# Even column split of the 576 tokens in the query projection, expert dot products and expert sum

A Trainium2 kernel in raw Bass, reviewed for correctness before it was run.

## The reference

~~~python
import math
import jax, jax.numpy as jnp
from jax import lax
import numpy as np
D_MODEL = 1024
BATCH = 1
SEQ = 512
DEPTH = 1
DEC_BATCH = 8
DEC_SEQ = 8
PAST_LEN = 4096
PAGE_SIZE = 128
MIX_WIDTH = D_MODEL
ML_WIDTH = MIX_WIDTH // 2
ML_HEADS = 4
ML_HD = ML_WIDTH // ML_HEADS
ML_CHUNK = 64
CONV_W = 4
RW_WIDTH = MIX_WIDTH - ML_WIDTH
RW_HD = 64
RW_HEADS = RW_WIDTH // RW_HD
DECAY_LORA = 64
AAA_LORA = 64
GATE_LORA = 128
PEER_HEADS = 8
N_KEYS = 128
N_EXPERTS = N_KEYS * N_KEYS
PEER_QDIM = 256
PEER_TOPK = 16
PEER_BLOCK = 128
NORM_EPS = 1e-6
ML_NORM_EPS = 1e-6
GN_EPS = RW_HD * 1e-5
M_INIT = -1e30
ML_COLS = 4 * ML_WIDTH + 2 * ML_HEADS
RW_COLS = 3 * RW_WIDTH + DECAY_LORA + AAA_LORA + GATE_LORA
IN_COLS = ML_COLS + RW_COLS
kernel_name = 'hymba_mlstm_rwkv7_peer_step'
def rmsnorm(x, g):
    xf = x.astype(jnp.float32)
    y = xf * lax.rsqrt(jnp.mean(xf * xf, axis=-1, keepdims=True) + NORM_EPS)
    return (y * g.astype(jnp.float32)).astype(x.dtype)
def head_norm(y, g, eps):
    mu = jnp.mean(y, axis=-1, keepdims=True)
    var = jnp.mean(jnp.square(y - mu), axis=-1, keepdims=True)
    y = (y - mu) * lax.rsqrt(var + eps)
    return y.reshape(y.shape[:2] + (-1,)) * g
def mlstm_chunkwise(q, k, v, ig, lf, C0, n0, m0):
    B, H, T, DH = q.shape
    L = math.gcd(T, ML_CHUNK)
    nc = T // L
    to_chunks = lambda a: jnp.moveaxis(a.reshape((B, H, nc, L) + a.shape[3:]), 2, 0)
    causal = jnp.tril(jnp.ones((L, L), dtype=bool))
    def chunk_step(carry, inp):
        C, n, m = carry
        qc, kc, vc, ic, fc = inp
        b = jnp.cumsum(fc, axis=-1)
        log_d = jnp.where(causal, b[..., :, None] - b[..., None, :] + ic[..., None, :], -jnp.inf)
        log_inter = b + m[..., None]
        m_t = jnp.maximum(log_inter, jnp.max(log_d, axis=-1))
        d = jnp.exp(log_d - m_t[..., None])
        s_inter = jnp.exp(log_inter - m_t)
        qk = jnp.einsum('bhtd,bhsd->bhts', qc, kc) * d
        num = s_inter[..., None] * jnp.einsum('bhtd,bhde->bhte', qc, C) + jnp.einsum('bhts,bhse->bhte', qk, vc)
        den = s_inter * jnp.einsum('bhtd,bhd->bht', qc, n) + jnp.sum(qk, axis=-1)
        h = num / jnp.maximum(jnp.abs(den), jnp.exp(-m_t))[..., None]
        m_new = m_t[..., -1]
        s_state = jnp.exp(b[..., -1] + m - m_new)
        w_chunk = jnp.exp(b[..., -1:] - b + ic - m_new[..., None])
        C_new = s_state[..., None, None] * C + jnp.einsum('bhs,bhsd,bhse->bhde', w_chunk, kc, vc)
        n_new = s_state[..., None] * n + jnp.einsum('bhs,bhsd->bhd', w_chunk, kc)
        return (C_new, n_new, m_new), h
    (C1, n1, m1), hs = lax.scan(chunk_step, (C0, n0, m0), tuple(to_chunks(a) for a in (q, k, v, ig, lf)))
    h = jnp.moveaxis(hs, 0, 2).reshape(B, H, T, DH)
    return h, C1, n1, m1
def mlstm_mixer(cols, conv0, C0, n0, m0, conv_w, conv_b, b_i, b_f, norm_g):
    B, T, _ = cols.shape
    qk_raw = cols[..., :2 * ML_WIDTH]
    v = cols[..., 2 * ML_WIDTH:3 * ML_WIDTH]
    o = cols[..., 3 * ML_WIDTH:4 * ML_WIDTH]
    ig = cols[..., 4 * ML_WIDTH:4 * ML_WIDTH + ML_HEADS] + b_i
    fg = cols[..., 4 * ML_WIDTH + ML_HEADS:] + b_f
    ext = jnp.concatenate([conv0, qk_raw], axis=1)
    qk = conv_b + sum(ext[:, j:j + T] * conv_w[j] for j in range(CONV_W))
    qk = jax.nn.silu(qk)
    heads = lambda a: a.reshape(B, T, ML_HEADS, ML_HD).transpose(0, 2, 1, 3)
    q = heads(qk[..., :ML_WIDTH])
    k = heads(qk[..., ML_WIDTH:]) * (ML_HD ** -0.5)
    h, C1, n1, m1 = mlstm_chunkwise(q, k, heads(v), ig.transpose(0, 2, 1),
                                    jax.nn.log_sigmoid(fg).transpose(0, 2, 1), C0, n0, m0)
    h = head_norm(h.transpose(0, 2, 1, 3), norm_g, ML_NORM_EPS) * jax.nn.sigmoid(o)
    return h, C1, n1, m1, ext[:, T:]
def rwkv7_mixer(cols, shift0, S0, mu, w0, w2, a0, a2, g2, k_k, k_a, r_k, gn_g, gn_b):
    B, T, _ = cols.shape
    W = RW_WIDTH
    prev = jnp.concatenate([shift0[:, None, :], cols[:, :-1]], axis=1)
    xs = cols + (prev - cols) * mu
    r, k, v = xs[..., :W], xs[..., W:2 * W], xs[..., 2 * W:3 * W]
    wd = xs[..., 3 * W:3 * W + DECAY_LORA]
    ad = xs[..., 3 * W + DECAY_LORA:3 * W + DECAY_LORA + AAA_LORA]
    gd = xs[..., 3 * W + DECAY_LORA + AAA_LORA:]
    w_log = -jax.nn.softplus(-(w0 + jnp.tanh(wd) @ w2)) - 0.5
    decay = jnp.exp(-jnp.exp(w_log))
    a = jax.nn.sigmoid(a0 + ad @ a2)
    g = jax.nn.sigmoid(gd) @ g2
    kk = k * k_k
    k = k * (1.0 + (a - 1.0) * k_a)
    heads = lambda t: t.reshape(B, T, RW_HEADS, RW_HD)
    r, k, v, kk, a, decay = map(heads, (r, k, v, kk, a, decay))
    kk = kk / jnp.maximum(jnp.linalg.norm(kk, axis=-1, keepdims=True), 1e-12)
    def step(S, inp):
        rt, wt, kt, vt, kkt, at = inp
        sa = jnp.einsum('bhvk,bhk->bhv', S, -kkt)
        S = S * wt[:, :, None, :] + sa[..., None] * (kkt * at)[:, :, None, :] + vt[..., None] * kt[:, :, None, :]
        return S, jnp.einsum('bhvk,bhk->bhv', S, rt)
    S1, ys = lax.scan(step, S0, tuple(jnp.swapaxes(t, 0, 1) for t in (r, decay, k, v, kk, a)))
    y = head_norm(jnp.swapaxes(ys, 0, 1), gn_g, GN_EPS) + gn_b
    y = y + (jnp.sum(r * k * r_k, axis=-1, keepdims=True) * v).reshape(B, T, W)
    return y * g, S1, cols[:, -1]
def peer(h, w_q, sub_keys, u_emb, v_emb):
    B, T, D = h.shape
    n = B * T
    n_blocks = -(-n // PEER_BLOCK)
    flat = jnp.pad(h.reshape(n, D), ((0, n_blocks * PEER_BLOCK - n), (0, 0))).reshape(n_blocks, PEER_BLOCK, D)
    def block(xb):
        q = (xb @ w_q).astype(jnp.float32).reshape(PEER_BLOCK, PEER_HEADS, 2, PEER_QDIM // 2)
        s = jnp.einsum('bhpd,hpkd->bhpk', q, sub_keys.astype(jnp.float32))
        sv, si = lax.top_k(s, PEER_TOPK)
        cand = (sv[:, :, 0, :, None] + sv[:, :, 1, None, :]).reshape(PEER_BLOCK, PEER_HEADS, PEER_TOPK * PEER_TOPK)
        cv, ci = lax.top_k(cand, PEER_TOPK)
        i1 = jnp.take_along_axis(si[:, :, 0], ci // PEER_TOPK, axis=-1)
        i2 = jnp.take_along_axis(si[:, :, 1], ci % PEER_TOPK, axis=-1)
        idx = i1 * N_KEYS + i2
        gate = jax.nn.softmax(cv, axis=-1)
        act = jax.nn.gelu(jnp.einsum('bhkd,bd->bhk', u_emb[idx], xb).astype(jnp.float32), approximate=False)
        return jnp.einsum('bhk,bhkd->bd', (gate * act).astype(v_emb.dtype), v_emb[idx])
    out = lax.map(block, flat)
    return out.reshape(-1, D)[:n].reshape(B, T, D).astype(h.dtype)
def hybrid_layer(x, C0, n0, m0, conv0, S0, shift0,
                 norm_mix_g, w_in, ml_conv_w, ml_conv_b, ml_b_i, ml_b_f, ml_norm_g,
                 rw_mu, rw_w0, rw_w2, rw_a0, rw_a2, rw_g2, rw_k_k, rw_k_a, rw_r_k, rw_gn_g, rw_gn_b,
                 w_out, norm_ffn_g, peer_w_q, peer_sub_keys, peer_u, peer_v):
    f32 = jnp.float32
    cols = (rmsnorm(x, norm_mix_g) @ w_in).astype(f32)
    ml_out, C1, n1, m1, conv1 = mlstm_mixer(cols[..., :ML_COLS], conv0.astype(f32), C0.astype(f32),
                                            n0.astype(f32), m0.astype(f32), ml_conv_w, ml_conv_b,
                                            ml_b_i, ml_b_f, ml_norm_g)
    rw_out, S1, shift1 = rwkv7_mixer(cols[..., ML_COLS:], shift0.astype(f32), S0.astype(f32), rw_mu,
                                     rw_w0, rw_w2, rw_a0, rw_a2, rw_g2, rw_k_k, rw_k_a, rw_r_k,
                                     rw_gn_g, rw_gn_b)
    mix = jnp.concatenate([ml_out, rw_out], axis=-1).astype(x.dtype)
    x = x + mix @ w_out
    x = x + peer(rmsnorm(x, norm_ffn_g), peer_w_q, peer_sub_keys, peer_u, peer_v)
    return x, (C1, n1, m1, conv1, S1, shift1)
def trunk(x, states, layer_weights, norm_final_g):
    new = [[] for _ in states]
    for l in range(DEPTH):
        lw = [w[l] for w in layer_weights]
        x, st = hybrid_layer(x, *[s[l] for s in states], *lw)
        for lst, s_new, s_old in zip(new, st, states):
            lst.append(s_new.astype(s_old.dtype))
    return rmsnorm(x, norm_final_g), [jnp.stack(lst) for lst in new]
def setup_inputs(seed: int = 0) -> dict:
    key = jax.random.key(seed)
    ks = iter(jax.random.split(key, 40))
    nrm = lambda shape, scale: scale * jax.random.normal(next(ks), shape, jnp.float32)
    unif = lambda shape, lo, hi: jax.random.uniform(next(ks), shape, jnp.float32, lo, hi)
    L = DEPTH
    return {
        'x_prompt': nrm((BATCH, SEQ, D_MODEL), 1.0),
        'x_sample': nrm((DEC_BATCH, DEC_SEQ, D_MODEL), 1.0),
        'state_mlstm_C': nrm((L, DEC_BATCH, ML_HEADS, ML_HD, ML_HD), 0.05),
        'state_mlstm_n': nrm((L, DEC_BATCH, ML_HEADS, ML_HD), 0.5),
        'state_mlstm_m': nrm((L, DEC_BATCH, ML_HEADS), 1.0),
        'state_mlstm_conv': nrm((L, DEC_BATCH, CONV_W - 1, 2 * ML_WIDTH), 1.0),
        'state_rwkv_S': nrm((L, DEC_BATCH, RW_HEADS, RW_HD, RW_HD), 0.3),
        'state_rwkv_shift': nrm((L, DEC_BATCH, RW_COLS), 1.0),
        'norm_mix_g': 1.0 + nrm((L, D_MODEL), 0.02),
        'w_in': nrm((L, D_MODEL, IN_COLS), D_MODEL ** -0.5),
        'ml_conv_w': nrm((L, CONV_W, 2 * ML_WIDTH), 0.5),
        'ml_conv_b': nrm((L, 2 * ML_WIDTH), 0.02),
        'ml_b_i': nrm((L, ML_HEADS), 0.1),
        'ml_b_f': unif((L, ML_HEADS), 3.0, 6.0),
        'ml_norm_g': 1.0 + nrm((L, ML_WIDTH), 0.02),
        'rw_mu': unif((L, RW_COLS), 0.0, 1.0),
        'rw_w0': unif((L, RW_WIDTH), -6.0, 1.0),
        'rw_w2': nrm((L, DECAY_LORA, RW_WIDTH), 0.1),
        'rw_a0': nrm((L, RW_WIDTH), 0.1),
        'rw_a2': nrm((L, AAA_LORA, RW_WIDTH), 0.1),
        'rw_g2': nrm((L, GATE_LORA, RW_WIDTH), GATE_LORA ** -0.5),
        'rw_k_k': 0.85 + nrm((L, RW_WIDTH), 0.02),
        'rw_k_a': 1.0 + nrm((L, RW_WIDTH), 0.02),
        'rw_r_k': nrm((L, RW_HEADS, RW_HD), 0.1),
        'rw_gn_g': 1.0 + nrm((L, RW_WIDTH), 0.02),
        'rw_gn_b': nrm((L, RW_WIDTH), 0.02),
        'w_out': nrm((L, MIX_WIDTH, D_MODEL), MIX_WIDTH ** -0.5),
        'norm_ffn_g': 1.0 + nrm((L, D_MODEL), 0.02),
        'peer_w_q': nrm((L, D_MODEL, PEER_HEADS * PEER_QDIM), D_MODEL ** -0.5),
        'peer_sub_keys': nrm((L, PEER_HEADS, 2, N_KEYS, PEER_QDIM // 2), (PEER_QDIM // 2) ** -0.5),
        'peer_u': nrm((L, N_EXPERTS, D_MODEL), D_MODEL ** -0.5),
        'peer_v': nrm((L, N_EXPERTS, D_MODEL), PEER_HEADS ** -0.5),
        'norm_final_g': 1.0 + nrm((D_MODEL,), 0.02),
    }
def reference(x_prompt, x_sample, state_mlstm_C, state_mlstm_n, state_mlstm_m, state_mlstm_conv,
              state_rwkv_S, state_rwkv_shift,
              norm_mix_g, w_in, ml_conv_w, ml_conv_b, ml_b_i, ml_b_f, ml_norm_g,
              rw_mu, rw_w0, rw_w2, rw_a0, rw_a2, rw_g2, rw_k_k, rw_k_a, rw_r_k, rw_gn_g, rw_gn_b,
              w_out, norm_ffn_g, peer_w_q, peer_sub_keys, peer_u, peer_v, norm_final_g):
    layer_weights = (norm_mix_g, w_in, ml_conv_w, ml_conv_b, ml_b_i, ml_b_f, ml_norm_g,
                     rw_mu, rw_w0, rw_w2, rw_a0, rw_a2, rw_g2, rw_k_k, rw_k_a, rw_r_k, rw_gn_g, rw_gn_b,
                     w_out, norm_ffn_g, peer_w_q, peer_sub_keys, peer_u, peer_v)
    f32 = jnp.float32
    z = lambda *s: jnp.zeros((DEPTH, BATCH) + s, f32)
    prompt_states = (z(ML_HEADS, ML_HD, ML_HD), z(ML_HEADS, ML_HD),
                     jnp.full((DEPTH, BATCH, ML_HEADS), M_INIT, f32), z(CONV_W - 1, 2 * ML_WIDTH),
                     z(RW_HEADS, RW_HD, RW_HD), z(RW_COLS))
    sample_states = (state_mlstm_C, state_mlstm_n, state_mlstm_m, state_mlstm_conv,
                     state_rwkv_S, state_rwkv_shift)
    y_prompt, (p_C, p_n, p_m, p_conv, p_S, p_shift) = trunk(x_prompt, prompt_states, layer_weights, norm_final_g)
    y_sample, (s_C, s_n, s_m, s_conv, s_S, s_shift) = trunk(x_sample, sample_states, layer_weights, norm_final_g)
    return (y_prompt, y_sample, p_C, p_n, p_m, p_conv, p_S, p_shift, s_C, s_n, s_m, s_conv, s_S, s_shift)
_drawn_inputs = setup_inputs
def setup_inputs(seed=0):
    import zlib
    import numpy as np
    out = dict(_drawn_inputs(seed))
    spreads = {}
    factors = {'ml_norm_g': 46.742,
     'rw_k_a': 2.697,
     'rw_gn_g': 44.13,
     'rw_gn_b': 42.78,
     'norm_final_g': 20.362,
     'rw_k_k': 8.036,
     'norm_ffn_g': 19.259,
     'rw_r_k': 3.825}
    for name, (base, spread) in spreads.items():
        noise = np.random.default_rng([zlib.crc32(name.encode()), seed]).standard_normal(out[name].shape)
        drawn = base * np.exp(spread * noise) if base else spread * noise
        out[name] = __import__('jax').numpy.asarray(drawn.astype(out[name].dtype))
    for name, factor in factors.items():
        out[name] = (out[name] * factor).astype(out[name].dtype)
    return out
~~~

## The kernel before

This version passed the check below.

Parts that the change does not touch are left out, as marked.

~~~python
import concourse.bass as bass
from concourse import mybir
from contextlib import ExitStack
import math
D = 1024
SEQ = 512
NB, NS = 8, 8
SAMP = NB * NS
NT = SEQ + SAMP
KD = D // 128
MLH = 4
NE = 128 * 128
PT = SEQ // 128
TILES = [(t * 128, 128) for t in range(PT)] + [(SEQ, SAMP)]
MCH = 128
RCH = 64
CW = 4
RT_TILES = 14
EXQ = 3 + SEQ + NB * (NS + 3)
EXR = 1 + SEQ + NB * (NS + 1)
HEADS, TOPK = 8, 16
GE = 4
EG = NE // 128 // GE
GU = 2
UG = NE // 128 // GU
PLAIN = [6, 6, 6, 6, 4]
GATED = [8, 8, 8, 8, 4]
PLAIN0 = [sum(PLAIN[:t]) + sum(GATED[:t]) for t in range(5)]
GATED0 = [PLAIN0[t] + PLAIN[t] for t in range(5)]
assert PLAIN0[4] + PLAIN[4] + GATED[4] == UG
QG = 4
GC = 32
NCH = NT // GC
NEG = -1.0e30
ML_END = 2056
PCOL = {}
_at = 0
for _n, _w in [("g_mix", 8), ("conv_w", 32), ("conv_b", 8), ("ml_g", 4), ("mu", 14), ("w0", 4), ("a0", 4),
               ("k_k", 4), ("k_a", 4), ("r_k", 4), ("gn_g", 4), ("gn_b", 4)]:
    PCOL[_n] = _at
    _at += _w
NPAR = _at
def hybrid_step(nc, xT_d, x_d, par_d, small_d, conv0_d, shift0_d, cn0_d, s0_d, w_in, w2_d, a2_d, g2_d,
                w_out, gffn_d, gfin_d, w_q, sub_d, pu, pv,
                y_o, cn_p_o, m_o, conv_o, s_p_o, shift_o, cn_s_o, s_s_o):
    f32 = mybir.dt.float32
    f32r = mybir.dt.float32r
    u32 = mybir.dt.uint32
    ALU = mybir.AluOpType
    ACT = mybir.ActivationFunctionType
    AX = mybir.AxisListType
    ctx = ExitStack()
    with ctx:
        def sb(name, shape, dt=f32, scope=ctx):
            return scope.enter_context(nc.sbuf_tensor(name, shape, dt))
        def sem(name):
            return ctx.enter_context(nc.semaphore(name))
        bank = [ctx.enter_context(nc.psum_tensor(f"bank{i}", [128, 512], f32)) for i in range(8)]
        ident = sb("ident", [128, 128])
        ones = sb("ones", [128, 128])
        eps_t = sb("eps_t", [128, 4])
        mix_sc = ExitStack()
        mixT = sb("mixT", [128, KD, NT], scope=mix_sc)
        mix_sc.close()
        xlo = sb("xlo", [128, KD, NT], f32r)
        mixers = ExitStack()
        blk = sb("blk", [128, 128], scope=mixers)
        id64 = sb("id64", [128, 64], scope=mixers)
        negm = sb("negm", [128, 128], scope=mixers)
        negs = sb("negs", [64, 64], scope=mixers)
        seqm = sb("seqm", [64, NB], scope=mixers)
        mask4 = sb("mask4", [128, 4, 128], scope=mixers)
        mask4s = sb("mask4s", [64, 4, 64], scope=mixers)
        mask3 = sb("mask3", [128, 3, 128], scope=mixers)
        masks = sb("masks", [64, 64], scope=mixers)
        mtmp = sb("mtmp", [128, 3, 128], scope=mixers)
        selr = sb("selr", [4, MLH, 128], scope=mixers)
        rst_m = sb("rst_m", [4, NT], scope=mixers)
        rst_r = sb("rst_r", [128, NT], scope=mixers)
        par = sb("par", [128, NPAR], scope=mixers)
# ... lines 81 to 128 left out
        X = {n: sb("rw_" + n, [128, NT], scope=rwk) for n in
             ["d", "r", "k", "v", "sw", "av", "gv", "cum", "cm", "Ep", "En", "kk", "t", "kf",
              "be", "ka", "bv", "reff", "y"]}
        AR = sb("rw_AR", [128, 2, NT], scope=rwk)
# ... lines 133 to 135 left out
        XM = [[sb(f"XM{u}_{i}", [128, 3, 128], scope=rwk) for i in range(2)] for u in range(4)]
        TB = [sb(f"TB{u}", [128, 2, 128], scope=rwk) for u in range(4)]
        NV = [sb(f"NV{u}", [128, 64], scope=rwk) for u in range(4)]
        TS = [sb(f"TS{u}", [128, 128], scope=rwk) for u in range(4)]
# ... lines 140 to 142 left out
        PH = sb("PH", [128, 8, 64], scope=rwk)
        GtS = sb("GtS", [128, 8, 64], scope=rwk)
        PHS = sb("PHS", [128, 8, 64], scope=rwk)
# ... lines 146 to 161 left out
        sq_late = w_flat[:, 5 * D:6 * D]
        acc = mixT
        xfT = mixT
        first = ExitStack()
        x1_sc = ExitStack()
# ... lines 167 to 173 left out
        sub_sc.close()
        actb = sb("actb", [128, 2, GU, NT], scope=first)
        early = ExitStack()
        qT = sb("qT", [128, 16, NT], scope=early)
        early.close()
        norms = ExitStack()
# ... lines 180 to 210 left out
        x1_d = nc.dram_tensor("residual_scratch", [NT, D], f32, kind="Internal").ap()
        act_d = nc.dram_tensor("act_scratch", [EG, 128, GE * NT], f32, kind="Internal").ap()
        gate_d = nc.dram_tensor("gate_scratch", [NCH, 128, 128, GC], f32, kind="Internal").ap()
# ... lines 214 to 236 left out
        PANELS = [(0, 512), (512, 512), (1024, 512), (1536, 512), (2048, 8),
                  (ML_END, 512), (ML_END + 512, 512), (ML_END + 1024, 512), (ML_END + 1536, 256)]
        JOBS = []
# ... lines 240 to 246 left out
        NJ = len(JOBS)
        def main_samp(ap):
            return [ap[:, 0:SEQ], ap[:, SEQ:NT]]
        GROUPS = [[0, 1], [2, 3], [4]]
        def units(g):
            return [(t, h) for t in GROUPS[g] for h in range(2)]
        ULIST = [(p, g, u) for p in range(4) for g in range(3) for u in range(len(units(g)))]
# ... lines 254 to 429 left out
        def _(act):
# ... lines 431 to 452 left out
            for ji, (kind, p, c0, w, d) in enumerate(JOBS):
                b = 2 * (ji % 2)
                act.wait_ge(s_pj, ji + 1)
                if kind == "v":
                    n = TILES[d][1]
                    act.activation(vaug[0:n, d, :, 0:128], bank[b][0:n, :].rearrange("p (h e) -> p h e", h=MLH),
                                   ACT.Copy).then_inc(s_pe, 1)
                    own(s_pe)
                    continue
# ... lines 462 to 473 left out
                ext, lead = (ext_q, 3) if kind == "q" else (ext_r, 1)
                act.activation(ext[:, d, lead:lead + SEQ], bank[b][:, :], ACT.Copy)
                act.activation(ext[:, d, lead + SEQ:].rearrange("p (b s) -> p b s", b=NB)[:, :, lead:],
                               bank[b + 1][:, 0:SAMP].rearrange("p (b s) -> p b s", b=NB), ACT.Copy).then_inc(s_pe, 1)
                own(s_pe)
            act.wait_ge(S("gate_abs"), 1)
# ... lines 480 to 487 left out
            for h in range(MLH):
                for i in range(3):
                    act.wait_ge(S("bcast_done"), 3 * h + i + 1)
                    b = 2 * (i % 2)
                    act.activation(bc[:, i, 0:SEQ], bank[b][:, :], ACT.Copy)
                    act.activation(bc[:, i, SEQ:NT], bank[b + 1][:, 0:SAMP], ACT.Copy).then_inc(S("bcast_copied"), 1)
                    own(S("bcast_copied"))
                for i in range(2):
# ... lines 496 to 498 left out
                act.wait_ge(S("ktok_done"), h + 1)
                act.activation(ktok[:, 0:PT, :], bank[4][:, :].rearrange("p (t d) -> p t d", t=PT), ACT.Copy)
                act.activation(ktok[0:SAMP, PT, :], bank[5][0:SAMP, 0:128], ACT.Copy).then_inc(S("ktok_ready"), 1)
                own(S("ktok_ready"))
                act.wait_ge(S("dlog_ready"), h + 1)
# ... lines 504 to 516 left out
            for p in range(4):
                act.wait_ge(S("lora_done"), p + 1)
                for b, name, fn, bias in ((0, "sw", ACT.Sigmoid, "w0"), (2, "av", ACT.Sigmoid, "a0"), (4, "gv", ACT.Copy, None)):
                    for dst, src in zip(main_samp(X[name]), (bank[b][:, :], bank[b + 1][:, 0:SAMP])):
                        if bias:
# ... lines 522 to 534 left out
                for g, tiles in enumerate(GROUPS):
                    us = units(g)
                    n = TILES[tiles[0]][1]
                    for li, t in enumerate(tiles):
                        c_tok += 1
                        act.wait_ge(S("tok_done"), c_tok)
                        act.activation(tok4[0:n, li, :, :], bank[4 * li + 3][0:n, :].rearrange("p (a d) -> p a d", a=4),
                                       ACT.Copy).then_inc(S("tok_ready"), 1)
                        own(S("tok_ready"))
                    nst = 4 if n == 128 else 3
                    for u in range(len(us)):
                        c_nv += 1
                        act.wait_ge(S("nv_done"), c_nv)
                        act.activation(NV[u][0:n, :], bank[2 * u + 1][0:n, 0:64], ACT.Copy).then_inc(S("nv_ready"), 1)
                        own(S("nv_ready"))
                    for s in range(nst - 1):
                        for u in range(len(us)):
                            act.wait_ge(S("stage_done"), (c_stg := c_stg + 1))
                            act.activation(XM[u][s % 2][0:n, 0:2, 0:n],
                                           bank[2 * u][0:n, 0:2 * n].rearrange("p (a d) -> p a d", a=2),
                                           ACT.Copy).then_inc(S("powers_ready"), 1)
                            own(S("powers_ready"))
                    c_stg += len(us)
                    if n == 128:
                        for m in range(2):
                            for u in range(len(us)):
                                c_mg += 1
                                act.wait_ge(S("merge_a"), c_mg)
                                act.activation(TB[u][:, :, :], bank[2 * u][:, 0:256].rearrange("p (a d) -> p a d", a=2),
                                               ACT.Copy).then_inc(S("merge_b"), 1)
                                own(S("merge_b"))
                    for u in range(len(us)):
                        c_ts += 1
                        act.wait_ge(S("ts_done"), c_ts)
                        act.activation(TS[u][0:n, :], bank[2 * u][0:n, 0:128], ACT.Copy).then_inc(S("ts_ready"), 1)
                        own(S("ts_ready"))
                    for li, t in enumerate(tiles):
                        c_y0 += 1
                        act.wait_ge(S("gh_done"), c_y0)
                        t0 = TILES[t][0]
                        act.activation(X["y"][:, t0:t0 + n], bank[4 * li][:, 128:128 + n], ACT.Copy).then_inc(S("y0_ready"), 1)
                        own(S("y0_ready"))
                act.wait_ge(S("gvar_done"), p + 1)
                act.activation(X["d"][:, 0:SEQ], bank[7][:, :], ACT.Sqrt, bias=eps_t[:, 1:2], scale=1.0 / 64)
                act.activation(X["d"][:, SEQ:NT], bank[0][:, 0:SAMP], ACT.Sqrt, bias=eps_t[:, 1:2], scale=1.0 / 64
                               ).then_inc(S("gstd_ready"), 1)
                own(S("gstd_ready"))
            for t, (t0, n) in enumerate(TILES):
                act.wait_ge(S("x1_ready"), 6 + t)
                link(act.activation(sqs[0:n, :], x1[0:n, t, :], ACT.Square, accum_out=st[0:n, t, 0:1]))
                act.activation(st[0:n, t, 1:2], st[0:n, t, 0:1], ACT.Sqrt, bias=eps_t[0:n, 0:1], scale=1.0 / D
                               ).then_inc(S("frms_ready"), 1)
                own(S("frms_ready"))
            for t, (t0, n) in enumerate(TILES):
                act.wait_ge(S("xfT_done"), t + 1)
                for half in range(2):
                    ins = act.activation(xfT[:, 4 * half:4 * half + 4, t0:t0 + n],
                                         bank[4 + 2 * (t % 2) + half][:, 0:4 * n].rearrange("p (k n) -> p k n", k=4), ACT.Copy)
                ins.then_inc(S("xfT_ready"), 1)
                own(S("xfT_ready"))
            for j in range(16):
                act.wait_ge(S("qproj_done"), j + 1)
                b = 2 * (j % 2)
                act.activation(qT[:, j, 0:SEQ], bank[b][:, :], ACT.Copy)
                act.activation(qT[:, j, SEQ:NT], bank[b + 1][:, 0:SAMP], ACT.Copy).then_inc(S("qT_ready"), 1)
            for t, (t0, n) in enumerate(TILES):
                act.wait_ge(S("scores_done"), t + 1)
                for b in range(4):
                    ins = act.activation(sca[0:n, t, 512 * b:512 * b + 512], bank[4 + b][0:n, :], ACT.Copy)
                ins.then_inc(S("scores_ready"), 1)
                own(S("scores_ready"))
            act.activation(xhi[:, :, :], xfT[:, :, :], ACT.Copy).then_inc(S("xhi_ready"), 1)
            act.sem_inc(S("dot_banks_free"), 2)
            act.sem_inc(S("gmat_copied"), 2)
            for q in range(2):
                act.sem_inc(s_act[q], 16)
                act.sem_inc(s_gst[q], 16)
            def split_u(i, step, g):
                act.wait_ge(s_u[g % 2], i * (8 * step) + 16 * (g // 2 + 1))
                act.wait_ge(S("dots_done"), i * (GU * step) + GU * (g + 1))
                act.activation(u_hi[:, g % 2, :, :], u_raw[:, g % 2, :, :], ACT.Copy).then_inc(S("u_hi_ready"), 1)
            def gelu_tile(i, step, g, e):
                q, b = g % 2, 2 * (e % 2)
                if e == 0:
                    act.wait_ge(s_act[q], i * (8 * step) + 16 * (g // 2 + 1))
                act.wait_ge(S("dots_done"), i * (GU * step) + (2 * GU + GU * g + e + 1))
                act.activation(actb[:, q, e, 0:SEQ], bank[b][:, :], ACT.Gelu)
                act.activation(actb[:, q, e, SEQ:NT], bank[b + 1][:, 0:SAMP], ACT.Gelu).then_inc(S("dot_banks_free"), 1)
            def store_acts(i, step, g):
                act.wait_ge(S("dot_banks_free"), i * (GU * step) + (GU * (g + 1) + 2))
                row = act_d[g // 2] if isinstance(i, int) else act_d[bass.ds(i * (step // 2) + g // 2, 1)].squeeze(0)
                q = g % 2
                act.dma_start(row[:, GU * NT * q:GU * NT * (q + 1)], actb[:, q, :, :].rearrange("p e n -> p (e n)")
                              ).then_inc(s_act[q], 16)
            def shift_exp(t):
                n = TILES[t][1]
                act.wait_ge(S("shifted"), t + 1)
                act.activation(gate[0:n, t, :], gate[0:n, t, :], ACT.Exp).then_inc(S("gexp_ready"), 1)
            def copy_quad(i, t, k):
                o = 4 * (k % 8)
                if k % 8 == 0:
                    act.wait_ge(s_gst[k // 8], i * 16 + 16 * (2 * t + 1))
                act.wait_ge(S("gmat_done"), i * 16 + (32 * t + k + 1))
                act.activation(gst[:, k // 8, :, o:o + 4].rearrange("p a t -> p t a"),
                               bank[5 + k % 2][:, :].rearrange("p (t a) -> p t a", t=4), ACT.Copy
                               ).then_inc(S("gmat_copied"), 1)
                if k % 8 == 7:
                    act.wait_ge(S("gmat_copied"), i * 16 + (2 + 32 * t + k + 1))
                    c = 4 * t + k // 8
                    chunk = gate_d[c] if isinstance(i, int) else gate_d[bass.ds(i * 2 + c, 1)].squeeze(0)
                    act.dma_start(chunk, gst[:, k // 8, :, :]).then_inc(s_gst[k // 8], 16)
            act.wait_ge(s_x1s, 16 * 5)
            act.wait_ge(S("scores_done"), 5)
            act.sem_inc(S("dots_seen"), 1)
            split_u(0, 0, 0)
            for t in range(5):
                with act.Fori(0, PLAIN[t] // 2) as i:
                    for q in range(2):
                        g = PLAIN0[t] + q
                        split_u(i, 2, g + 1)
                        for e in range(GU):
                            gelu_tile(i, 2, g, e)
                        store_acts(i, 2, g)
                shift_exp(t)
                def gated(i, last=False):
                    for j in range(4):
                        g = GATED0[t] + j
                        if not (last and j == 3):
                            split_u(i, 4, g + 1)
                        for e in range(GU):
                            gelu_tile(i, 4, g, e)
                            for k in range(2):
                                copy_quad(i, t, 4 * j + 2 * e + k)
                        store_acts(i, 4, g)
# ... lines 669 to 673 left out
            def split_v(i, g):
                q = g % 2
                act.wait_ge(s_v[q], i * 16 + 16 * (g // 2 + 1))
                act.wait_ge(S("sum_done"), i * 16 + 8 * (g + 1))
                act.activation(v_hi[:, q, :], v_raw[:, q, :], ACT.Copy).then_inc(S("v_hi_ready"), 1)
                act.wait_ge(S("weights_ready"), i * 2 + (g + 1))
                act.activation(w_hi[:, q, :, :], wts[:, q, :, :], ACT.Copy).then_inc(S("w_hi_ready"), 1)
            with act.Fori(0, EG // 2) as i:
                for q in range(2):
# ... lines 683 to 690 left out
        def _(pe):
# ... lines 692 to 776 left out
            for p in range(4):
# ... lines 778 to 789 left out
                for g, tiles in enumerate(GROUPS):
# ... lines 791 to 819 left out
                    for s in range(nst):
                        for u in range(len(us)):
                            if s == 0:
                                M, MT = M3[u][0:n, 0, 0:n], G4[u][0:n, 0, 0:n]
# ... lines 824 to 840 left out
                    R = [XM[u][(nst - 1) % 2] for u in range(len(us))]
                    if n == 128:
# ... lines 843 to 860 left out
                        R = [XM[u][(nst + 1) % 2] for u in range(len(us))]
# ... lines 862 to 913 left out
                        ins = mm(bank[c % 2][hs, 0:64], Gt[hs, c, :], Sst[hs, c - 1, :], start=True, stop=True)
                    ins.then_inc(S("state_step"), 1)
                for c in range(1, 8):
                    for h in range(2):
                        hs = slice(64 * h, 64 * h + 64)
                        cs = slice(64 * c, 64 * c + 64)
                        mm(bank[3][hs, cs], Sst[hs, c - 1, :], X["reff"][hs, cs], start=True, stop=True)
                for b in range(NB):
                    for h in range(2):
                        hs = slice(64 * h, 64 * h + 64)
                        ins = mm(bank[4][hs, 8 * b:8 * b + 8], s0[hs, b, p, :], X["reff"][hs, SEQ + 8 * b:SEQ + 8 * b + 8],
                                 start=True, stop=True)
                ins.then_inc(S("y_inter"), 1)
                pe.wait_ge(S("y_full"), p + 1)
                both((5, 6), blk[:, :], X["y"], "gmean_done")
                pe.wait_ge(S("gsq_ready"), p + 1)
                both((7, 0), blk[:, :], X["kk"], "gvar_done")
            pe.wait_ge(S("mix_ready"), 8)
            for half in range(2):
                pe.wait_ge(s_ring[half], 16)
                for t, (t0, n) in enumerate(TILES):
                    jj = 5 * half + t
                    if jj >= 4:
                        pe.wait_ge(S("x1_ready"), jj - 3)
                    for kt in range(KD):
                        ins = mm(bank[jj % 4][0:n, :], mixT[:, kt, t0:t0 + n], wring[:, half, kt, :], start=kt == 0,
                                 stop=kt == KD - 1)
                    ins.then_inc(S("outproj_done"), 1)
            for t, (t0, n) in enumerate(TILES):
                pe.wait_ge(S("xf_ready"), t + 1)
                if t >= 2:
                    pe.wait_ge(S("xfT_ready"), t - 1)
                for kt in range(KD):
                    ins = pe.transpose(bank[4 + 2 * (t % 2) + kt // 4][:, n * (kt % 4):n * (kt % 4) + n],
                                       xf[0:n, t % 2, 128 * kt:128 * kt + 128], ident[0:n, 0:n])
                ins.then_inc(S("xfT_done"), 1)
            pe.wait_ge(S("xfT_ready"), 5)
            pe.wait_ge(S("x1_ready"), 10)
            for j in range(16):
                pp = j // 4
                pe.wait_ge(s_ring[pp % 2], 16 * (pp // 2 + 2))
                if j >= 2:
                    pe.wait_ge(S("qT_ready"), j - 1)
                b = 2 * (j % 2)
                for kt in range(KD):
                    lhsT = wring[:, pp % 2, kt, 128 * (j % 4):128 * (j % 4) + 128]
                    mm(bank[b][:, :], lhsT, xfT[:, kt, 0:SEQ], start=kt == 0, stop=kt == KD - 1)
                    ins = mm(bank[b + 1][:, 0:SAMP], lhsT, xfT[:, kt, SEQ:NT], start=kt == 0, stop=kt == KD - 1)
                ins.then_inc(S("qproj_done"), 1)
            pe.wait_ge(S("qT_ready"), 16)
            pe.wait_ge(s_sub, 16)
            for t, (t0, n) in enumerate(TILES):
                if t:
                    pe.wait_ge(S("scores_ready"), t)
                for j in range(16):
                    ins = mm(bank[4 + j // 4][0:n, 128 * (j % 4):128 * (j % 4) + 128], qT[:, j, t0:t0 + n], subT[:, j, :],
                             start=True, stop=True)
                ins.then_inc(S("scores_done"), 1)
            pe.wait_ge(S("scores_ready"), 5)
            def dots(i, step, g, e):
                q, b = g % 2, 2 * (e % 2)
                if e == 0:
                    pe.wait_ge(S("u_lo_ready"), i * step + (g + 1))
                pe.wait_ge(S("dot_banks_free"), i * (GU * step) + (GU * g + e + 1))
                es = slice(128 * e, 128 * e + 128)
                for kt in range(KD):
                    hi, lo = u_hi[:, q, kt, es], u_lo[:, q, kt, es]
                    xh, xl = xhi[:, kt, :], xlo[:, kt, :]
                    for m, (lhsT, rhs) in enumerate(((hi, xh), (hi, xl), (lo, xh))):
                        on = dict(start=kt == 0 and m == 0, stop=kt == KD - 1 and m == 2)
                        mm(bank[b][:, :], lhsT, rhs[:, 0:SEQ], **on)
                        ins = mm(bank[b + 1][:, 0:SAMP], lhsT, rhs[:, SEQ:NT], **on)
                ins.then_inc(S("dots_done"), 1)
            def gate_quad(i, t, k):
                pe.wait_ge(S("hot_a_ready"), i * 16 + (32 * t + k + 1))
                pe.wait_ge(S("hot_b_ready"), i * 16 + (32 * t + k + 1))
                pe.wait_ge(S("gmat_copied"), i * 16 + (32 * t + k + 1))
                for j in range(4):
                    slot = (4 * k + j) % 8
                    for part in range(2):
                        ins = mm(bank[5 + k % 2][:, 128 * j:128 * j + 128], hot_b[:, slot, :], hot_a[:, part, slot, :],
                                 start=part == 0, stop=part == 1)
                ins.then_inc(S("gmat_done"), 1)
            pe.sem_inc(S("dots_done"), 2 * GU)
            pe.wait_ge(S("xlo_ready"), 1)
            for t, (t0, n) in enumerate(TILES):
                with pe.Fori(0, PLAIN[t] // 2) as i:
                    for q in range(2):
                        for e in range(GU):
                            dots(i, 2, PLAIN0[t] + q, e)
                pe.wait_ge(S("routed"), t + 1)
                for a, src in enumerate((isel[0:n, 0, :], isel[0:n, 1, :], gate[0:n, t, :])):
                    ins = pe.transpose(bank[4][:, n * a:n * a + n], src, ident[0:n, 0:n])
                ins.then_inc(S("hk_done"), 1)
                def gated(i):
                    for j in range(4):
                        for e in range(GU):
                            dots(i, 4, GATED0[t] + j, e)
                            for k in range(2):
                                gate_quad(i, t, 4 * j + 2 * e + k)
                if t < 4:
                    with pe.Fori(0, GATED[t] // 4) as i:
                        gated(i)
                else:
                    gated(0)
            pe.sem_inc(S("sum_done"), 2 * KD)
            pe.wait_ge(S("dot_banks_free"), GU * UG + 2)
            pe.wait_ge(S("gmat_copied"), NT // 4 + 2)
            with pe.Fori(0, EG // 2) as i:
                for q in range(2):
                    pe.wait_ge(S("w_lo_ready"), i * 2 + (q + 1))
                    pe.wait_ge(S("v_lo_ready"), i * 2 + (q + 1))
                    for c in range(KD):
                        b = 2 * (c % 4)
                        pe.wait_ge(S("sum_banks_free"), i * 16 + (8 * q + c + 1))
                        for e in range(GE):
                            vs = slice(D * e + 128 * c, D * e + 128 * c + 128)
                            hi, lo = v_hi[:, q, vs], v_lo[:, q, vs]
                            for m, (lhsT, rhs) in enumerate(((hi, w_hi), (hi, w_lo), (lo, w_hi))):
                                on = dict(start=e == 0 and m == 0, stop=e == GE - 1 and m == 2)
                                mm(bank[b][:, :], lhsT, rhs[:, q, e, 0:SEQ], **on)
                                ins = mm(bank[b + 1][:, 0:SAMP], lhsT, rhs[:, q, e, SEQ:NT], **on)
                        ins.then_inc(S("sum_done"), 1)
            pe.wait_ge(S("sum_banks_free"), 4 + 8 * EG)
            for t, (t0, n) in enumerate(TILES):
                if t >= 4:
                    pe.wait_ge(S("x2_ready"), t - 3)
                for kt in range(KD):
                    ins = pe.transpose(bank[2 * (t % 4) + kt // 4][0:n, 128 * (kt % 4):128 * (kt % 4) + 128],
                                       acc[:, kt, t0:t0 + n], ident[:, :])
                ins.then_inc(S("back_done"), 1)
        @block.vector
        def _(dve):
            k = [0]
            def link(ins):
                k[0] += 1
                ins.then_inc(c_dve, 1)
                dve.wait_ge(c_dve, k[0])
            raised = {}
            def own(signal):
                raised[signal.name] = raised.get(signal.name, 0) + 1
                dve.wait_ge(signal, raised[signal.name])
            TT, TS_, STT = dve.tensor_tensor, dve.tensor_scalar, dve.scalar_tensor_tensor
            def seqs(ap, lead):
                return ap[:, lead + SEQ:].rearrange("p (b s) -> p b s", b=NB)
            def steps(ap):
                return ap.rearrange("p (b s) -> p b s", b=NB)
            dve.wait_ge(s_par, 16)
            dve.wait_ge(s_sd, 2)
            link(dve.reciprocal(rb[:, :], rb[:, :]))
            for kt in range(KD):
                STT(out=xnT[:, kt, :], in0=xnT[:, kt, :], scalar=pcol("g_mix", kt), in1=rb[:, :], op0=ALU.mult,
                    op1=ALU.mult).then_inc(s_xn, 1)
                own(s_xn)
            dve.wait_ge(s_init, 16 * 8)
            link(dve.tensor_copy(ext_q[:, :, 3 + SEQ:].rearrange("p c (b s) -> p c b s", b=NB)[:, :, :, 0:3], conv0[:, :, :, :]))
            link(dve.tensor_copy(ext_r[:, :, 1 + SEQ:].rearrange("p c (b s) -> p c b s", b=NB)[:, :, :, 0], shift0[:, :, :]))
            dve.wait_ge(s_const, 2)
            dve.wait_ge(s_pe, NJ)
            r = rows
            STT(out=r["l"][:, :], in0=gf[:, :], scalar=-1.0, in1=gf[:, :], op0=ALU.mult, op1=ALU.max).then_inc(S("gate_abs"), 1)
            own(S("gate_abs"))
            link(TS_(gf[:, :], gf[:, :], 0.0, None, ALU.min))
            dve.wait_ge(S("gate_log"), 1)
            link(TT(gf[:, :], gf[:, :], r["l"][:, :], ALU.subtract))
            link(dve.tensor_tensor_scan(r["b"][:, :], rst_m[:, :], gf[:, :], 0.0, ALU.mult, ALU.add))
            link(dve.tensor_tensor_scan(r["m"][:, 0:SEQ], gf[:, 0:SEQ], gi[:, 0:SEQ], NEG, ALU.add, ALU.max))
            for b in range(NB):
# ... lines 1082 to 1408 left out
                for h in range(HEADS):
                    link(TT(sc[0:n, 256 * h:256 * h + 256].rearrange("p (a b) -> p a b", a=16),
                            sv[0:n, 2 * h, :].unsqueeze(2).to_broadcast([n, 16, 16]),
                            sv[0:n, 2 * h + 1, :].unsqueeze(1).to_broadcast([n, 16, 16]), ALU.add))
                for h in range(HEADS):
                    top16(cv[0:n, h, :], ci[0:n, h, :], sc[0:n, 256 * h:256 * h + 256], sc2[0:n, :])
                gt = gate[0:n, t, :].rearrange("p (h k) -> p h k", h=HEADS)
                TT(gt, cv[0:n, :, :], cv[0:n, :, 0:1].to_broadcast([n, HEADS, 16]), ALU.subtract).then_inc(S("shifted"), 1)
                own(S("shifted"))
                cif = ci[0:n, :, :].rearrange("p h k -> p (h k)")
                link(TS_(cab[0:n, 0, :], cif, 4, None, ALU.logical_shift_right))
                link(TS_(cab[0:n, 1, :], cif, 15, None, ALU.bitwise_and))
                link(dve.tensor_copy(cabf[0:n, :, :], cab[0:n, :, :]))
                for side in range(2):
                    hot = sc[0:n, :].rearrange("p (k j) -> p k j", j=16)
                    link(TT(hot, cabf[0:n, side, :].unsqueeze(2).to_broadcast([n, 128, 16]),
                            io16[0:n, :].unsqueeze(1).to_broadcast([n, 128, 16]), ALU.is_equal))
                    hot4 = sc[0:n, :].rearrange("p (h k j) -> p h k j", h=HEADS, k=16)
                    link(TT(hot4, hot4, sif[0:n, side:16:2, :].unsqueeze(2).to_broadcast([n, HEADS, 16, 16]), ALU.mult))
                    link(dve.tensor_reduce(isel[0:n, side, :], hot, AX.X, ALU.add))
                dve.wait_ge(S("gexp_ready"), t + 1)
                link(dve.tensor_reduce(mx8[0:n, 0, :], gt, AX.X, ALU.add))
                link(dve.reciprocal(mx8[0:n, 1, :], mx8[0:n, 0, :]))
                TT(gt, gt, mx8[0:n, 1, :].unsqueeze(2).to_broadcast([n, HEADS, 16]), ALU.mult).then_inc(S("routed"), 1)
                own(S("routed"))
            dve.wait_ge(S("xhi_ready"), 1)
            TT(xlo[:, :, :], xfT[:, :, :], xhi[:, :, :].bitcast(f32), ALU.subtract).then_inc(S("xlo_ready"), 1)
            for t in range(5):
                route_tile(t)
                one_hots(t)
            dve.wait_ge(S("dots_done"), 2 * GU + GU * UG)
            link(dve.memset(acc[:, :, :], 0.0))
            dve.sem_inc(S("sum_banks_free"), 4)
            def weights(i, q):
                dve.wait_ge(s_grp[q], i * 32 + 32)
                for e in range(GE):
                    w = wts[:, q, e, :].rearrange("p (c t) -> p c t", c=NCH)
                    ins = TT(w, w, gring[:, q, :, e, :], ALU.mult)
                ins.then_inc(S("weights_ready"), 1)
            def split_weights(i, q):
                dve.wait_ge(S("w_hi_ready"), i * 2 + (q + 1))
                TT(w_lo[:, q, :, :], wts[:, q, :, :], w_hi[:, q, :, :].bitcast(f32), ALU.subtract).then_inc(S("w_lo_ready"), 1)
            def add_up(i, q, c):
                b = 2 * (c % 4)
                dve.wait_ge(S("sum_done"), i * 16 + (2 * KD + 8 * q + c + 1))
                dve.wait_ge(S("sum_banks_free"), i * 16 + max(8 * q + c - 3, 1))
                TT(acc[:, c, 0:SEQ], bank[b][:, :], acc[:, c, 0:SEQ], ALU.add)
                TT(acc[:, c, SEQ:NT], bank[b + 1][:, 0:SAMP], acc[:, c, SEQ:NT], ALU.add).then_inc(S("sum_banks_free"), 1)
            def turn(i, q, more=True):
                if more:
                    weights(i + q, 1 - q)
                for c in range(KD):
                    if c == 2 and more:
                        split_weights(i + q, 1 - q)
                    add_up(i, q, c)
            weights(0, 0)
            split_weights(0, 0)
            with dve.Fori(0, EG // 2 - 1) as i:
                turn(i, 0)
                turn(i, 1)
            turn(EG // 2 - 1, 0)
            turn(EG // 2 - 1, 1, more=False)
            dve.wait_ge(s_x1, 16 * 12)
            for t, (t0, n) in enumerate(TILES):
                dve.wait_ge(S("back_done"), t + 1)
                for half in range(2):
                    cs = slice(512 * half, 512 * half + 512)
                    last = TT(x1_late[0:n, t, cs], bank[2 * (t % 4) + half][0:n, :], x1_late[0:n, t, cs], ALU.add)
                last.then_inc(S("x2_ready"), 1)
                own(S("x2_ready"))
                dve.wait_ge(S("yrms_ready"), t + 1)
                link(dve.reciprocal(st[0:n, t, 3:4], st[0:n, t, 3:4]))
                STT(out=x1_late[0:n, t, :], in0=x1_late[0:n, t, :], scalar=st[0:n, t, 3:4], in1=gain[0:n, :], op0=ALU.mult, op1=ALU.mult
                    ).then_inc(S("y_ready"), 1)
                own(S("y_ready"))
_OUTS = [("y", (NT, D)), ("cn_p", (128, MLH, 129)), ("m", (4, 1 + NB)), ("conv", (128, 8, 1 + NB, 3)),
         ("s_p", (128, 4, 64)), ("shift", (128, RT_TILES, 1 + NB)), ("cn_s", (128, MLH, NB, 129)),
         ("s_s", (128, 4, NB, 64))]
def kernel(**inputs):
    import numpy as np
    import concourse.bacc as bacc
    from concourse.bass_utils import run_bass_kernel_spmd
    I = {k: np.asarray(v) for k, v in inputs.items()}
    tiles = lambda a: np.asarray(a).reshape(-1, 128).T
    x = np.concatenate([I["x_prompt"].reshape(SEQ, D), I["x_sample"].reshape(SAMP, D)])
    par = np.concatenate(
        [tiles(I["norm_mix_g"][0]), tiles(I["ml_conv_w"][0]), tiles(I["ml_conv_b"][0]), tiles(I["ml_norm_g"][0]),
         tiles(I["rw_mu"][0]), tiles(I["rw_w0"][0]), tiles(I["rw_a0"][0]), tiles(I["rw_k_k"][0]), tiles(I["rw_k_a"][0]),
         tiles(I["rw_r_k"][0]), tiles(I["rw_gn_g"][0]), tiles(I["rw_gn_b"][0])], axis=1)
    small = np.concatenate([I["ml_b_i"].T, I["ml_b_f"].T, I["state_mlstm_m"][0].T], axis=1)
    conv0 = I["state_mlstm_conv"][0].reshape(NB, 3, 8, 128).transpose(3, 2, 0, 1)
    shift0 = I["state_rwkv_shift"][0].reshape(NB, RT_TILES, 128).transpose(2, 1, 0)
    cn0 = np.concatenate([I["state_mlstm_C"][0].transpose(2, 0, 1, 3), I["state_mlstm_n"][0].transpose(2, 0, 1)[..., None]], axis=3)
    s0 = I["state_rwkv_S"][0].reshape(NB, 4, 2, 64, 64).transpose(2, 4, 0, 1, 3).reshape(128, NB, 4, 64)
# ... lines 1503 to 1511 left out
    for name, a in ins:
        a = np.ascontiguousarray(a)
        arrays["in_" + name] = a
        args.append(nc.dram_tensor("in_" + name, a.shape, mybir.dt.from_np(a.dtype), kind="ExternalInput").ap())
    for name, shape in _OUTS:
        args.append(nc.dram_tensor("out_" + name, shape, mybir.dt.float32, kind="ExternalOutput").ap())
# ... lines 1518 to 1533 left out
~~~

## The change

The 576 token columns (512 prompt, 64 sample) do not fit in one PSUM bank, so each product is issued as two matmuls into a pair of banks. This version replaces the 512 + 64 split with two halves of `HN = NT // 2` = 288 columns in the query projection, the expert dot products and the expert output sum. The ScalarE copies, the GELUs and the VectorE adds that empty those banks take the same halves. Instruction counts, semaphores and bank pairs stay as they were, and the aim is to replace the very short second matmul with two of equal, moderate width.

~~~diff
--- before.py
+++ after.py
@@ -30,8 +30,9 @@
 assert PLAIN0[4] + PLAIN[4] + GATED[4] == UG
 QG = 4
 GC = 32
 NCH = NT // GC
+HN = NT // 2
 NEG = -1.0e30
 ML_END = 2056
 PCOL = {}
 _at = 0
@@ -594,10 +595,10 @@
                 own(S("xfT_ready"))
             for j in range(16):
                 act.wait_ge(S("qproj_done"), j + 1)
                 b = 2 * (j % 2)
-                act.activation(qT[:, j, 0:SEQ], bank[b][:, :], ACT.Copy)
-                act.activation(qT[:, j, SEQ:NT], bank[b + 1][:, 0:SAMP], ACT.Copy).then_inc(S("qT_ready"), 1)
+                act.activation(qT[:, j, 0:HN], bank[b][:, 0:HN], ACT.Copy)
+                act.activation(qT[:, j, HN:NT], bank[b + 1][:, 0:HN], ACT.Copy).then_inc(S("qT_ready"), 1)
             for t, (t0, n) in enumerate(TILES):
                 act.wait_ge(S("scores_done"), t + 1)
                 for b in range(4):
                     ins = act.activation(sca[0:n, t, 512 * b:512 * b + 512], bank[4 + b][0:n, :], ACT.Copy)
@@ -617,10 +618,10 @@
                 q, b = g % 2, 2 * (e % 2)
                 if e == 0:
                     act.wait_ge(s_act[q], i * (8 * step) + 16 * (g // 2 + 1))
                 act.wait_ge(S("dots_done"), i * (GU * step) + (2 * GU + GU * g + e + 1))
-                act.activation(actb[:, q, e, 0:SEQ], bank[b][:, :], ACT.Gelu)
-                act.activation(actb[:, q, e, SEQ:NT], bank[b + 1][:, 0:SAMP], ACT.Gelu).then_inc(S("dot_banks_free"), 1)
+                act.activation(actb[:, q, e, 0:HN], bank[b][:, 0:HN], ACT.Gelu)
+                act.activation(actb[:, q, e, HN:NT], bank[b + 1][:, 0:HN], ACT.Gelu).then_inc(S("dot_banks_free"), 1)
             def store_acts(i, step, g):
                 act.wait_ge(S("dot_banks_free"), i * (GU * step) + (GU * (g + 1) + 2))
                 row = act_d[g // 2] if isinstance(i, int) else act_d[bass.ds(i * (step // 2) + g // 2, 1)].squeeze(0)
                 q = g % 2
@@ -956,10 +957,10 @@
                     pe.wait_ge(S("qT_ready"), j - 1)
                 b = 2 * (j % 2)
                 for kt in range(KD):
                     lhsT = wring[:, pp % 2, kt, 128 * (j % 4):128 * (j % 4) + 128]
-                    mm(bank[b][:, :], lhsT, xfT[:, kt, 0:SEQ], start=kt == 0, stop=kt == KD - 1)
-                    ins = mm(bank[b + 1][:, 0:SAMP], lhsT, xfT[:, kt, SEQ:NT], start=kt == 0, stop=kt == KD - 1)
+                    mm(bank[b][:, 0:HN], lhsT, xfT[:, kt, 0:HN], start=kt == 0, stop=kt == KD - 1)
+                    ins = mm(bank[b + 1][:, 0:HN], lhsT, xfT[:, kt, HN:NT], start=kt == 0, stop=kt == KD - 1)
                 ins.then_inc(S("qproj_done"), 1)
             pe.wait_ge(S("qT_ready"), 16)
             pe.wait_ge(s_sub, 16)
             for t, (t0, n) in enumerate(TILES):
@@ -980,10 +981,10 @@
                     hi, lo = u_hi[:, q, kt, es], u_lo[:, q, kt, es]
                     xh, xl = xhi[:, kt, :], xlo[:, kt, :]
                     for m, (lhsT, rhs) in enumerate(((hi, xh), (hi, xl), (lo, xh))):
                         on = dict(start=kt == 0 and m == 0, stop=kt == KD - 1 and m == 2)
-                        mm(bank[b][:, :], lhsT, rhs[:, 0:SEQ], **on)
-                        ins = mm(bank[b + 1][:, 0:SAMP], lhsT, rhs[:, SEQ:NT], **on)
+                        mm(bank[b][:, 0:HN], lhsT, rhs[:, 0:HN], **on)
+                        ins = mm(bank[b + 1][:, 0:HN], lhsT, rhs[:, HN:NT], **on)
                 ins.then_inc(S("dots_done"), 1)
             def gate_quad(i, t, k):
                 pe.wait_ge(S("hot_a_ready"), i * 16 + (32 * t + k + 1))
                 pe.wait_ge(S("hot_b_ready"), i * 16 + (32 * t + k + 1))
@@ -1030,10 +1031,10 @@
                             vs = slice(D * e + 128 * c, D * e + 128 * c + 128)
                             hi, lo = v_hi[:, q, vs], v_lo[:, q, vs]
                             for m, (lhsT, rhs) in enumerate(((hi, w_hi), (hi, w_lo), (lo, w_hi))):
                                 on = dict(start=e == 0 and m == 0, stop=e == GE - 1 and m == 2)
-                                mm(bank[b][:, :], lhsT, rhs[:, q, e, 0:SEQ], **on)
-                                ins = mm(bank[b + 1][:, 0:SAMP], lhsT, rhs[:, q, e, SEQ:NT], **on)
+                                mm(bank[b][:, 0:HN], lhsT, rhs[:, q, e, 0:HN], **on)
+                                ins = mm(bank[b + 1][:, 0:HN], lhsT, rhs[:, q, e, HN:NT], **on)
                         ins.then_inc(S("sum_done"), 1)
             pe.wait_ge(S("sum_banks_free"), 4 + 8 * EG)
             for t, (t0, n) in enumerate(TILES):
                 if t >= 4:
@@ -1451,10 +1452,10 @@
             def add_up(i, q, c):
                 b = 2 * (c % 4)
                 dve.wait_ge(S("sum_done"), i * 16 + (2 * KD + 8 * q + c + 1))
                 dve.wait_ge(S("sum_banks_free"), i * 16 + max(8 * q + c - 3, 1))
-                TT(acc[:, c, 0:SEQ], bank[b][:, :], acc[:, c, 0:SEQ], ALU.add)
-                TT(acc[:, c, SEQ:NT], bank[b + 1][:, 0:SAMP], acc[:, c, SEQ:NT], ALU.add).then_inc(S("sum_banks_free"), 1)
+                TT(acc[:, c, 0:HN], bank[b][:, 0:HN], acc[:, c, 0:HN], ALU.add)
+                TT(acc[:, c, HN:NT], bank[b + 1][:, 0:HN], acc[:, c, HN:NT], ALU.add).then_inc(S("sum_banks_free"), 1)
             def turn(i, q, more=True):
                 if more:
                     weights(i + q, 1 - q)
                 for c in range(KD):
~~~

## The check

The check is the build for the chip, then a run in the instruction-level simulator with its race detector on. The run must end, and the outputs must be finite and agree with the reference within bounds. The ways it can end:

A. it passes
B. a data race: two accesses to the same memory (SBUF, PSUM or DRAM) that nothing orders, a PSUM bank conflict among them
C. a semaphore race: a wait that different increments can meet, or an increment or clear that is not ordered with a wait and can change what the wait sees
D. deadlock or hang: instructions wait on each other for ever, whether the build finds the cycle, the simulator stops, or the run times out
E. NaN or inf turns up in an output or on the way
F. wrong values: finite, but they differ from the reference by more than the check allows
G. a read of memory that was never written or still holds another tile's data, or an access out of bounds
H. the build refuses the kernel: no space, an operand or instruction that the hardware rules do not allow, or a check of the builder such as low-precision accumulation
I. the chip stops the program with an error

## The review, before the run

**Do producers and consumers agree?** This is the main risk, because a bank pair filled 288/288 and read 512/64 would give wrong or unwritten columns. Three producers change.
- The query projection writes `bank[b][:, 0:HN]` and `bank[b + 1][:, 0:HN]`. The `qT` copies read exactly those and write `0:HN` and `HN:NT`.
- `dots` writes the same two ranges, and its reader `gelu_tile` is changed alike.
- The sum loop writes the same ranges, and its reader `add_up` is changed alike.

`NT` = 576, so `HN` = 288 and 288 + 288 covers every column once. No shown reader of these products keeps the old split. `main_samp` and `both` still use 512/64, but only for the mixers, which the change leaves alone.

**Bank size and operands.** 288 fp32 values are 1152 bytes, inside a 2 KiB bank. The Trainium skill's PSUM page limits one matmul output to one bank of 512 fp32. The second half starts at byte 1152 of a row, which is element aligned.

**Accumulation groups.** The two halves interleave over `kt` and `m`, but in different banks, so one `start` cannot clear the other's written bits. `start`/`stop` are shared through `on` as before. Columns 288 to 511 keep old data, and nothing shown reads them from these products.

**Bank footprint.** The odd banks grow from 64 to 288 columns, so columns 64 to 287 need earlier users closed off.
- Query projection, banks 1 and 3: the output projection used them in full, and `pe.wait_ge(S("x1_ready"), 10)` covers its readers.
- Dots, banks 0 to 3: `qT_ready` ≥ 16 precedes them. The transposes use bank 4 and gate quads banks 5 and 6, so they are disjoint.
- Sum, bank 5: gate quads end with `gmat_copied` ≥ 576/4 + 2 = 146.
- Sum, bank 7: scores were copied under `scores_ready` ≥ 5.
- Sum, bank 4: the VectorE releases it through `sum_banks_free` only after routing and the linked memset.

**Semaphore counts.** Each pair still carries one increment, on its second instruction.
- `qT_ready` reaches 16, and job j waits for j − 1, which frees the pair used two jobs earlier.
- `dot_banks_free` starts at 2. Dot number d waits for d + 1, so d − 1 GELUs are done, covering the one on its pair.
- `sum_banks_free` starts at 4 and gains 16 per trip over 16 trips. It ends at 260, equal to `4 + 8 * EG`.

No count depended on the widths.

**Read-modify-write of `acc`.** Add number k waits for `sum_banks_free` ≥ k − 3, so k − 7 earlier adds are complete. Add k − 8, the previous one on the same `c`, is among them. It used the same halves, so each half meets only its own predecessor. The increment is on the second TT and the first precedes it on the same in-order engine, as before.

**Readiness of inputs.** Column 288 cuts through token tile 2 (256 to 383), which would matter if tiles were released singly. The query projection waits for `xfT_ready` ≥ 5. Dots wait for `xlo_ready`, whose writer processes the whole tensor after `xhi_ready`. `w_hi` and `w_lo` are written for all 576 columns. `store_acts` sends whole `actb` rows after both GELUs are counted.

**Numerics.** Each output column keeps its contraction order and its three hi/lo products. Sample columns now go through wider matmuls of the same dtype, the route that the prompt columns already passed.

**Least trusted place.** It is the expert sum with `add_up`: it now covers more of banks 5 and 7 and updates `acc` in place over 16 trips. The counts above close it. The left-out routing code could hide a reader of an odd bank, but the banks are the same ones as before.

Chances: A 94%, B 2%, C 0.5%, D 0.5%, E 0.5%, F 1%, G 0.5%, H 0.5%, I 0.5%.

Forecast: A

## The result

The version passed the check.

## Which parts matter

Each of these was run through the same check:

- the change without its part at lines 598 to 599 (from `act.activation(qT[:, j, 0:SEQ], bank[b][:, :], ACT.Copy)`) of the kernel before: gave wrong values ("output 0 (1, 512, 1024): relative error 3.871e-01 (under 2e-2 is asked for); farthest at (0, 392, 520): -45.1810417175293 for 19.917999267578125 / output 1 (8, 8, 1024): relative error 6.129e-01 (under 2e-2 is asked for); farthest at (4, 6, 242): -4.86738920211792 for 56.49140930175781 / output 2 (1, 1, 4, 128, 128): relative error 8.065e-06 (under 2e-2 is asked for); farthest at (0, 0, 3, 25, 99): -0.6509487628936768 for -0.6509612202644348")
- the change without its part at lines 621 to 622 (from `act.activation(actb[:, q, e, 0:SEQ], bank[b][:, :], ACT.Gelu)`) of the kernel before: gave wrong values ("output 0 (1, 512, 1024): relative error 3.512e-01 (under 2e-2 is asked for); farthest at (0, 495, 284): -47.53041458129883 for 28.770275115966797 / output 1 (8, 8, 1024): relative error 4.956e-01 (under 2e-2 is asked for); farthest at (5, 3, 144): 51.30803298950195 for -8.839095115661621 / output 2 (1, 1, 4, 128, 128): relative error 8.065e-06 (under 2e-2 is asked for); farthest at (0, 0, 3, 25, 99): -0.6509487628936768 for -0.6509612202644348")
- the change without its part at lines 960 to 961 (from `mm(bank[b][:, :], lhsT, xfT[:, kt, 0:SEQ], start=kt == 0, stop=kt == K`) of the kernel before: gave wrong values ("output 0 (1, 512, 1024): relative error 3.799e-01 (under 2e-2 is asked for); farthest at (0, 297, 528): 44.681190490722656 for -23.82497787475586 / output 1 (8, 8, 1024): relative error 5.820e-01 (under 2e-2 is asked for); farthest at (1, 1, 160): 21.042579650878906 for -38.698219299316406 / output 2 (1, 1, 4, 128, 128): relative error 8.065e-06 (under 2e-2 is asked for); farthest at (0, 0, 3, 25, 99): -0.6509487628936768 for -0.6509612202644348")

## Why

The split holds because every product that changed width changed together with its reader, and everything that orders the bank pairs stayed as it was.

**Query projection.** The matmuls write `bank[b][:, 0:HN]` and `bank[b + 1][:, 0:HN]`. The copies read the same ranges into `qT[:, j, 0:HN]` and `qT[:, j, HN:NT]`. 288 + 288 = 576 covers each token once.

Two runs decide that both sides are needed:
- Without the new copies, tokens 288 to 511 come from columns of `bank[b]` that this product no longer writes. The samples come from `bank[b + 1][:, 0:SAMP]`, which now holds tokens 288 to 351. The run gave wrong values, with prompt error 3.871e-01, farthest at token 392.
- Without the new matmuls, tokens 288 to 351 read the sample columns and later ones read leftovers of `bank[b + 1]`. The prompt error was 3.799e-01, farthest at token 297, which is column 9 of the odd bank and so a sample token's product.

**Expert dots.** `dots` and `gelu_tile` form the same kind of pair. Leaving out the new GELU ranges gave 3.512e-01 on the prompt and 4.956e-01 on the samples, farthest at prompt token 495.

In all three runs the farthest prompt token lies at or above 288. Tokens 0 to 287 sit in the same bank columns under both splits, so a mismatch at the copy itself spares them. Output 2 stays at 8.065e-06, as it comes from the mixers before these products.

These slips showed as wrong values, not as a race. The semaphores order the pair whichever columns are read, and the leftover columns had been written by earlier users such as the full-width output projection.

**Reuse of the pairs.** Counting from zero, dot d waits for `dot_banks_free` ≥ d + 1. The count starts at 2, so GELUs 0 to d − 2 are done, and d − 2 is the previous user of that pair. In the expert sum, job k waits for `sum_banks_free` ≥ k + 1 from a start of 4. So adds 0 to k − 4 are done, and k − 4 is the previous user. The final wait, `4 + 8 * EG` = 260, is met by the start of 4 and 16 rounds of 16 adds (15 loop trips and one unrolled round). None of these numbers holds a width.

**Wider odd banks.** Columns 64 to 287 of the odd banks are new to these products. Their earlier users are closed before each phase:
- `pe.wait_ge(S("x1_ready"), 10)` stands before the query projection.
- `pe.wait_ge(S("qT_ready"), 16)` stands before the dots.
- `pe.wait_ge(S("scores_ready"), 5)`, also before the dots, closes the scores in bank 7, which the expert sum uses later.
- `pe.wait_ge(S("dot_banks_free"), GU * UG + 2)` and `pe.wait_ge(S("gmat_copied"), NT // 4 + 2)` stand before the expert sum.

**The sum into `acc`.** `add_up` takes the same halves as its matmuls. Its wait leaves adds 0 to k − 8 complete, and k − 8 is the previous add into the same `c`.

**Not settled.** Leaving out the new ranges in `dots`, in the expert-sum matmuls or in `add_up` was not run. By the same reading each would give wrong values. No timing is shown, so whether equal halves are faster is open too.

## On a chip

The pass does not show that the single increment on the second instruction of each pair also covers the first one's data on silicon. For matmuls the Trainium skill's PSUM page says they complete in program order; for the ScalarE and VectorE pairs it says only that the queues are strict FIFO, and this reliance on order was already in the code before the change. Any gain in time is likewise open, since nothing shown measures it.

## The review in hindsight

The forecast of A was right. The deciding step was the first one, where each of the three producers was matched with its reader: "The query projection writes `bank[b][:, 0:HN]` and `bank[b + 1][:, 0:HN]`. The `qT` copies read exactly those and write `0:HN` and `HN:NT`." The runs with one side left out confirm that this was the right first risk, and the review's prediction that a mismatch "would give wrong or unwritten columns" fits the wrong values that they report.

The second useful step was to treat the growth of the odd banks from 64 to 288 columns as a separate question and to close earlier users by waits. The counts for `dot_banks_free` and `sum_banks_free` also hold when redone.

The review did not say which of its failure letters a mismatch would take. The three runs show wrong values, because the leftover columns were ordered and already written. This is not a flaw in the forecast.

## What to carry to other kernels

When a tensor is split differently across PSUM banks, list every producer and every reader of each pair and check that all use the same ranges. Leaving one side on the old split gave plain wrong values in all three runs here, and the check reported no race. Check separately any bank that is now used more widely than before: its earlier users on other engines, in the same quadrants, must be ordered before the new use, as the waits do here. Counts that carry no width may stay as they are where the number of increments and the order of bank use also stay, as here; confirm that by redoing them.
